# A change to a kernel

A Trainium2 kernel in Tile for eight cores. Each change is traced through the code before it is run; then its result is given, and at the end why.

## The inputs

From the reference program:

~~~python
D_MODEL = 1024
BATCH = 1
SEQ = 512
DEPTH = 1
CHUNK = 64
N_META = 16
D_CONV = D_MODEL // 4
CONV_WIDTH = 31
N_Q_HEADS = 8
N_KV_HEADS = 2
HEAD_DIM = 64
D_ATTN = N_Q_HEADS * HEAD_DIM
D_KV = N_KV_HEADS * HEAD_DIM
WINDOW = 128
N_PREV_CHUNKS = WINDOW // CHUNK - 1
N_HGRN_HEADS = 4
HGRN_DIM = 64
D_HGRN = N_HGRN_HEADS * HGRN_DIM
D_MIX = D_CONV + D_ATTN + D_HGRN
IN_SPLITS = (2 * D_CONV, D_ATTN, D_KV, D_KV, D_HGRN, D_HGRN, D_HGRN, D_HGRN)
D_IN_PROJ = 2 * D_CONV + D_ATTN + 2 * D_KV + 4 * D_HGRN
N_GROUPS = 4
EXPERTS_PER_GROUP = 8
N_EXPERTS = N_GROUPS * EXPERTS_PER_GROUP
TOP_K = 2
D_EXPERT = D_MODEL // 4
EPS = 1e-6
kernel_name = "hymba_chunked_conv_swa_hgrn2_hmoe"
_drawn_inputs = setup_float32
def setup_float32(seed: int = 0) -> dict:
    key = jax.random.key(0)
    ks = jax.random.split(key, 24)
    def n(k, shape, scale):
        return scale * jax.random.normal(k, shape, jnp.float32)
    return {
        "x": n(ks[0], (BATCH, SEQ, D_MODEL), 1.0),
        "meta_tokens": n(ks[1], (N_META, D_MODEL), 1.0),
        "mix_norm": 1.0 + n(ks[2], (DEPTH, D_MODEL), 0.02),
        "w_in": n(ks[3], (DEPTH, D_MODEL, D_IN_PROJ), D_MODEL ** -0.5),
        "conv_dw_w": n(ks[4], (DEPTH, CONV_WIDTH, D_CONV), CONV_WIDTH ** -0.5),
        "conv_dw_b": n(ks[5], (DEPTH, D_CONV), 0.02),
        "conv_ln_g": 1.0 + n(ks[6], (DEPTH, D_CONV), 0.02),
        "conv_ln_b": n(ks[7], (DEPTH, D_CONV), 0.02),
        "attn_sinks": n(ks[8], (DEPTH, N_Q_HEADS), 0.5),
        "hgrn_lb_logits": n(ks[9], (DEPTH, D_HGRN), 0.5),
        "hgrn_norm_g": 1.0 + n(ks[10], (DEPTH, D_HGRN), 0.02),
        "w_out": n(ks[11], (DEPTH, D_MIX, D_MODEL), D_MIX ** -0.5),
        "ffn_norm": 1.0 + n(ks[12], (DEPTH, D_MODEL), 0.02),
        "w_router_group": n(ks[13], (DEPTH, D_MODEL, N_GROUPS), D_MODEL ** -0.5),
        "b_router_group": n(ks[14], (DEPTH, N_GROUPS), 0.01),
        "w_router_expert": n(ks[15], (DEPTH, D_MODEL, N_EXPERTS), D_MODEL ** -0.5),
        "b_router_expert": n(ks[16], (DEPTH, N_EXPERTS), 0.01),
        "w_exp_gate": n(ks[17], (DEPTH, N_EXPERTS, D_MODEL, D_EXPERT), D_MODEL ** -0.5),
        "w_exp_up": n(ks[18], (DEPTH, N_EXPERTS, D_MODEL, D_EXPERT), D_MODEL ** -0.5),
        "w_exp_down": n(ks[19], (DEPTH, N_EXPERTS, D_EXPERT, D_MODEL), D_EXPERT ** -0.5),
        "final_norm": 1.0 + n(ks[20], (D_MODEL,), 0.02),
    }
def setup_float32(seed=0):
    import zlib
    import numpy as np
    out = dict(_drawn_inputs(seed))
    spreads = {}
    factors = {'conv_ln_g': 9.369,
     'conv_ln_b': 3.949,
     'attn_sinks': 15.319,
     'hgrn_norm_g': 11.845,
     'b_router_group': 11.442,
     'b_router_expert': 12.745,
     'final_norm': 8.67,
     'ffn_norm': 2.673}
    for name, (base, spread) in spreads.items():
        noise = np.random.default_rng([zlib.crc32(name.encode()), seed]).standard_normal(out[name].shape)
        drawn = base * np.exp(spread * noise) if base else spread * noise
        out[name] = __import__('jax').numpy.asarray(drawn.astype(out[name].dtype))
    for name, factor in factors.items():
        out[name] = (out[name] * factor).astype(out[name].dtype)
    return out
def setup_inputs():
    return {k: jnp.asarray(v).astype(jnp.bfloat16) for k, v in setup_float32(0).items()}
~~~

## The kernel

This version passes the check below. Parts that the changes do not touch are left out, as marked.

~~~python
import numpy as np
import ml_dtypes
import concourse.tile as tile
import concourse.bass as bass
from concourse import mybir
BF = mybir.dt.bfloat16
F32 = mybir.dt.float32
I32 = mybir.dt.int32
U8 = mybir.dt.uint8
ALU = mybir.AluOpType
AF = mybir.ActivationFunctionType
AX = mybir.AxisListType
G8 = [list(range(8))]
EPS = 1e-6
C = 96
# ... lines 16 to 18 left out
def _consts():
    bf = ml_dtypes.bfloat16
    r = np.arange(128)
    ident = np.eye(128)
# ... lines 23 to 31 left out
    dist = np.full((128, 4, 208), 1.0e9, np.float32)
    for j in range(4):
        for rr in range(128):
            qc = 2 * j + rr // 64
            qpos = 16 + 128 * j + rr
            kk = 128 * j - 64 + np.arange(192)
# ... lines 38 to 41 left out
    masks = np.zeros((128, 6, 128), np.uint8)
    for li, m in enumerate((0, 1, 2, 4, 8, 16)):
# ... lines 44 to 53 left out
def kernel(tc, ins, outs):
# ... lines 55 to 59 left out
    eye_d = nc.inline_tensor(np.eye(8, dtype=np.float32), name="eye_const")
    slope_d = nc.inline_tensor(np.array([[-8.0 * 2.0 ** -(i + 1)] for i in range(8)], np.float32), name="slope_const")
    V, S, P, T = nc.vector, nc.scalar, nc.gpsimd, nc.tensor
    def dbg(name, ap):
# ... lines 64 to 71 stand in the diff
            return pp.tile([128, n], dt, name=name, tag="b", bufs=4)
        def ph(name):
            return pp.tile([128, 2, 512], F32, name=name, tag="h", bufs=2)
        pid = nc.sync.partition_id()
        oth = pid + 1 - 2 * (pid % 2)
        half = pid // 2
        quad = pid // 4
        D_ = nc.sync.dma_start
        xt = st([128, 5, 1024], BF, "xt")
        x = ins["x"]
        for a in range(4):
            S.dma_start(out=xt[:, a, :], in_=x[0, a * 128:(a + 1) * 128, :])
        S.dma_start(out=xt[0:16, 4, :], in_=ins["meta_tokens"][:, :])
        NCB = 128 * 3 + 32 + C + 64
        cb = st([128, NCB], BF, "cb")
        D_(out=cb[:], in_=cb_d[:, :])
        ident, lt, pqb, i4 = cb[:, 0:128], cb[:, 128:256], cb[:, 256:384], cb[:, 384:416]
        iota1 = cb[:, 416:416 + C]
# ... lines 90 to 95 stand in the diff
            D_(out=wt[:, :, col0:col0 + n], in_=w_in[0, :, bass.ds(start, n)].rearrange("(k p) c -> p k c", p=128))
        ldw(0, 64, half * 64 + 1280)
        ldw(64, 64, half * 64 + 1536)
        ldw(128, 32, pid * 32 + 256)
        ldw(160, 32, pid * 32)
        ldw(192, 32, pid * 32 + 1792)
        ldw(224, 32, oth * 32 + 1792)
        ldw(256, 32, pid * 32 + 2048)
        ldw(288, 64, quad * 64 + 1152)
        ldw(352, 64, pid * 64 + 512)
# ... lines 106 to 109 left out
        D_(out=cwn[0:7], in_=cdw[0, 0:28, bass.ds(pid * 32, 32)].rearrange("(m j) c -> m j c", j=4))
        D_(out=cwn[7:8, 0:3, :], in_=cdw[0, 28:31, bass.ds(pid * 32, 32)].rearrange("(m j) c -> m j c", m=1))
        masks = st([128, 6, 128], U8, "masks")
        D_(out=masks[:], in_=mask_d[:, :].rearrange("p (l t) -> p l t", l=6))
        dist = st([128, 4, 208], F32, "dist")
        D_(out=dist[:], in_=dist_d[:, :].rearrange("p (j t) -> p j t", j=4))
        oh8 = st([128, 8], F32, "oh8")
        D_(out=oh8[:], in_=eye_d[bass.ds(pid, 1), :].to_broadcast([128, 8]))
        slope = st([128, 1], F32, "slope")
        D_(out=slope[:], in_=slope_d[bass.ds(pid, 1), :].to_broadcast([128, 1]))
        sink_b = st([128, 1], BF, "sink_b")
        D_(out=sink_b[:], in_=ins["attn_sinks"][0:1, bass.ds(pid, 1)].to_broadcast([128, 1]))
        ngb = st([128, 32], BF, "ngb")
        D_(out=ngb[:], in_=ins["hgrn_norm_g"][0:1, bass.ds(pid * 32, 32)].to_broadcast([128, 32]))
        cvb = st([64, 3, 256], BF, "cvb")
        D_(out=cvb[:, 0, :], in_=ins["conv_dw_b"][0:1, :].to_broadcast([64, 256]))
        D_(out=cvb[:, 1, :], in_=ins["conv_ln_g"][0:1, :].to_broadcast([64, 256]))
        D_(out=cvb[:, 2, :], in_=ins["conv_ln_b"][0:1, :].to_broadcast([64, 256]))
        wo = st([128, 8, 1024], BF, "wo")
        w_out = ins["w_out"]
        D_(out=wo[:, 0:2, :], in_=w_out[0, 0:256, :].rearrange("(k p) n -> p k n", p=128))
        for r in range(8):
# ... lines 132 to 140 stand in the diff
            D_(out=gffn[32 * q:32 * q + 32, :], in_=ins["ffn_norm"][0:1, cs].to_broadcast([32, 256]))
            D_(out=gfin[32 * q:32 * q + 32, :], in_=ins["final_norm"][cs].rearrange("(o d) -> o d", o=1).to_broadcast([32, 256]))
# ... lines 143 to 171 stand in the diff
        P.memset(pTp[:], 0.0)
        pTm = st([128, 512], BF, "pTm")
        P.memset(pTm[:], 0.0)
        Hs = st([128, 2, 544], BF, "Hs")
        P.memset(Hs[:], 0.0)
        identf = st([128, 128], F32, "identf")
        V.tensor_copy(identf[:], ident)
        pqf = st([128, 128], F32, "pqf")
        P.tensor_copy(pqf[:], pqb)
        xTb = st([128, 8, 528], BF, "xTb")
        gmp = pb("gmp", 8, BF)
        T.transpose(gmp[:, 0:8], gm8[:], ident[0:8, 0:8])
# ... lines 184 to 209 stand in the diff
        rsp = ph("rsp")
        for (b, c0, a, n) in ((0, 0, 4, 16), (0, 16, 0, 128), (0, 144, 1, 128), (1, 0, 2, 128), (1, 128, 3, 128)):
            T.matmul(rsp[:, b, c0:c0 + n], rst[:, a:a + 1].to_broadcast([128, 128]), identf[:, 0:n], start=True, stop=True)
        rsH = st([128, 272], F32, "rsH")
        S.activation(rsH[0:64, :], rsp[0:64, 0, 0:272], AF.Copy, scale=0.5)
# ... lines 215 to 236 stand in the diff
        projH(pq_, 0, 64, False, True)
        uf = st([128, 272], F32, "uf")
        V.tensor_mul(uf[:], pf[:, 0:272], rsH[:])
        tf = st([128, 272], F32, "tf")
        S.activation(tf[:], uf[:], AF.Tanh)
        f = st([128, 272], F32, "f")
        V.tensor_scalar(f[:], tf[:], 0.5, 0.5, ALU.mult, ALU.add)
        kk = st([128, 272], F32, "kk")
        V.tensor_scalar(kk[:], tf[:], -0.5, 0.5, ALU.mult, ALU.add)
# ... lines 246 to 253 left out
        while m < 256:
            nb = 256 // (2 * m)
            fv = Fs[m].rearrange("p (n h) -> p n h", h=2)
# ... lines 257 to 260 left out
        Km = st([128, 16], F32, "Km")
# ... lines 262 to 264 left out
        while m < 16:
            nb = 16 // (2 * m)
            kv = Km[:].rearrange("p (n h m) -> p n h m", h=2, m=m)
            fv = Fm.rearrange("p (n h) -> p n h", h=2)
# ... lines 269 to 275 left out
        P.tensor_copy(Fsh[64:128, :], Fs[256][0:64, :])
        P.tensor_scalar(Km[64:128, :], Km[64:128, :], Fsh[64:128, :], None, ALU.mult)
        def small_level(li, kt, qt):
            pl = ph("pl")
            for H in range(2):
                hs = slice(64 * H, 64 * H + 64)
                for b2 in range(2):
# ... lines 283 to 302 stand in the diff
                    hs = slice(64 * H, 64 * H + 64)
                    if m == 32:
                        for b2 in range(2):
                            for i in (0, 2):
                                c = b2 * 128 + i * 32
                                T.matmul(pl[32 * i:32 * i + 32, H, b2 * 32:b2 * 32 + 32], K[hs, c:c + 32], Q[hs, c + 32:c + 64], start=True, stop=True, tile_position=(64 * H, 32 * i))
                    elif m == 64:
                        for b2 in range(2):
# ... lines 311 to 341 stand in the diff
        V.tensor_copy(cw[:], cwp[:, 0:8])
        cwd = st([128, 8, 32], BF, "cwd")
        for m in range(8):
            V.tensor_scalar(cwd[:, m, :], i4, cw[:, m:m + 1], None, ALU.mult)
        pC = pb("pC")
# ... lines 347 to 351 left out
        for H in range(2):
            c0 = 0 if H == 0 else 16
            V.tensor_mul(uC[64 * H:64 * H + 64, c0:], pC[64 * H:64 * H + 64, c0:272], rsH[64 * H:64 * H + 64, c0:])
            rows = slice(64 * H + 32, 64 * H + 64)
            S.activation(tC[rows, c0:], uC[64 * H:64 * H + 32, c0:], AF.Tanh)
            V.scalar_tensor_tensor(hC[rows, c0:], tC[rows, c0:], 1.0, uC[rows, c0:], ALU.add, ALU.mult)
            S.copy(chl[rows, 0, c0:], hC[rows, c0:])
            V.tensor_sub(chl[rows, 1, c0:], hC[rows, c0:], chl[rows, 0, c0:])
            for j in range(4):
# ... lines 361 to 366 stand in the diff
            for h in range(2):
                for m in range(8):
                    lv = Hs[:, h, 4 * m + b:4 * m + b + 509:4]
                    T.matmul(pcv[:, b * 32:b * 32 + 32], lv, cwd[:, m, :], start=(i == 0), stop=(i == 15))
                    i += 1
        csend = st([128, 4, 32], F32, "csend")
        V.tensor_copy(csend[:].rearrange("p b c -> p (b c)"), pcv[:, 0:128])
        crecv = st([64, 8, 32], F32, "crecv")
# ... lines 375 to 439 stand in the diff
        for j in range(4):
            T.transpose(pT[:, j * 128:(j + 1) * 128], pr[:, j, 64:192], ident)
            if j > 0:
                T.transpose(pT2[64:128, j * 128:(j + 1) * 128], pr[:, j, 0:64], ident, tile_position=(0, 64))
            T.transpose(pT2[0:16, j * 128:(j + 1) * 128], pr[:, j, 192:208], ident, tile_position=(0, 0))
        S.copy(pTs[:], pT[:])
# ... lines 446 to 448 left out
        po = pb("po")
        for j in range(4):
            sl = slice(j * 128, (j + 1) * 128)
            T.matmul(po[0:64, sl], vb[:, j, :], pTs[:, sl], start=True, stop=False)
            if j > 0:
                T.matmul(po[0:64, sl], vb[:, j - 1, :], pTp[:, sl], start=False, stop=False)
            T.matmul(po[0:64, sl], vb[:, 4, :], pTm[:, sl], start=False, stop=True)
        S.copy(asend[:], po[0:64, :])
        dbg("asend", asend[:])
        Ya = st([128, 4, 64], BF, "Ya")
        with tc.collective(replica_groups=G8, shared_outs=[Ya[:]], sems=1) as cc:
            inc = cc.remote_dma_broadcast_einops(Ya[:], asend[:], remote_sem=cc.sems[0], rearrange="R (c p) (S t) -> S (R p) c t", sizes=dict(c=4, t=64))
            cc.wait_inc(cc.sems[0], inc, acquire=[Ya[:]])
# ... lines 462 to 474 stand in the diff
        S.activation(osq[:], oh[:, 0:256], AF.Square)
        hr = st([128, 4], F32, "hr")
        V.tensor_reduce(hr[:], osq[:].rearrange("p (b e) -> p b e", b=4), AX.X, ALU.add)
        V.tensor_scalar(hr[:], hr[:], 1.0 / 64, EPS, ALU.mult, ALU.add)
        P.tensor_tensor(hr[:], hr[:], negh[:, 0:4], ALU.pow)
        V.tensor_tensor(gg[:], gg[:], hr[:].unsqueeze(2).to_broadcast([128, 4, 32]), ALU.mult)
        yh = st([128, 4, 32], F32, "yh")
        V.tensor_tensor(yh[:], gg[:], oh[:, 0:256].rearrange("p (b e) -> p b e", b=4)[:, :, 0:32], ALU.mult)
        dbg("yh", yh[:].rearrange("p b e -> p (b e)"))
        yb = st([128, 4, 2, 32], BF, "yb")
        S.copy(yb[:, :, 0, :], yh[:])
        V.tensor_sub(yb[:, :, 1, :], yh[:], yb[:, :, 0, :])
        pyt = pb("pyt", 512, BF)
        for tb in range(4):
            T.transpose(pyt[0:64, tb * 128:(tb + 1) * 128], yb[:, tb].rearrange("p h e -> p (h e)"), ident)
        hsend = st([64, 512], BF, "hsend")
        V.tensor_copy(hsend[:], pyt[0:64, :])
        Yh = st([128, 4, 64], BF, "Yh")
# ... lines 493 to 498 stand in the diff
        z = st([64, 256], F32, "z")
        V.tensor_add(z[:], crecv[:].rearrange("p r c -> p (r c)"), cvf[:, 0, :])
        bst = st([64, 6], F32, "bst")
# ... lines 502 to 505 left out
        V.tensor_scalar(rv[:], mv[:, 1:2], EPS, None, ALU.add)
        P.tensor_tensor(rv[:], rv[:], negh[0:64, 0:1], ALU.pow)
        V.tensor_scalar(z[:], z[:], mv[:, 0:1], rv[:], ALU.subtract, ALU.mult)
# ... lines 509 to 517 left out
        for h_ in range(2):
# ... lines 519 to 536 left out
        jk = st([128, 256], F32, "jk")
        jk2 = st([128, 256], F32, "jk2")
        def rowscale(hj, name, n):
            s_ = st([128, n], F32, "s_" + name)
            for i, hp in enumerate(hj):
                if i == 0:
                    S.activation(jk[:], hp, AF.Square, accum_out=s_[:, i:i + 1])
                else:
                    V.scalar_tensor_tensor(jk2[:], hp, 1.0, hp, ALU.mult, ALU.mult, accum_out=s_[:, i:i + 1])
            pS = pb("ps_" + name, 64)
            T.matmul(pS[:, 0:n], pqf[:], s_[:], start=True, stop=True)
            r_ = st([128, n], F32, "r_" + name)
# ... lines 549 to 568 stand in the diff
                    T.transpose(xtp[:, (fb * 2 + j) * 128:(fb * 2 + j + 1) * 128], src[:, j, fb * 128:(fb + 1) * 128], ident)
            for fb in range(2):
                (S.copy if fb == 0 else V.tensor_copy)(xT[:, 2 * hl + fb].rearrange("p q j t -> p j q t"),
# ... lines 572 to 584 stand in the diff
        pen = st([64, 4], F32, "pen")
        V.tensor_scalar(pen[:], lg[:, 0:4], gmx[:], -1.0e30, ALU.is_lt, ALU.mult)
        ngm = st([64, 1], F32, "ngm")
        V.tensor_scalar(ngm[:], gmx[:], -1.0, None, ALU.mult)
        eg = st([64, 4], F32, "eg")
        gs = st([64, 1], F32, "gs")
        S.activation(eg[:], lg[:, 0:4], AF.Exp, bias=ngm[:], accum_out=gs[:])
        le = st([64, 32], F32, "le")
        V.tensor_tensor(le[:].rearrange("p (g e) -> p g e", g=4), lg[:, 4:36].rearrange("p (g e) -> p g e", g=4),
# ... lines 594 to 603 left out
        V.scalar_tensor_tensor(dn[:], e2[:], 1.0, gs[:], ALU.add, ALU.mult)
        V.reciprocal(dn[:], dn[:])
        ms2 = st([64, 32], F32, "ms2")
        V.tensor_scalar(ms2[:], le[:], top[:, 1:2], dn[:], ALU.is_ge, ALU.mult)
        cs_ = st([64, 32], BF, "cs_")
        V.tensor_mul(cs_[:], ee[:], ms2[:])
        dbg("comb", ee[:])
        cw8 = st([128, 4, 32], BF, "cw8")
# ... lines 612 to 617 stand in the diff
        V.tensor_reduce(w[:], wsel[:], AX.X, ALU.add)
        mk = st([128, 16], BF, "mk")
        V.tensor_scalar(mk[:], w[:], 0.0, None, ALU.is_gt)
        pc = pb("pc", 64)
        T.matmul(pc[:, 0:16], lt, mk[:], start=True, stop=False, skip_group_check=True)
        for s_ in range(1, 4):
            T.matmul(pc[:, 4 * s_:16], ones_b[:], mk[:, 0:16 - 4 * s_], start=False, stop=(s_ == 3), skip_group_check=True)
        pos = st([128, 16], F32, "pos")
        V.scalar_tensor_tensor(pos[:], pc[:, 0:16], 1.0, mk[:], ALU.add, ALU.mult)
# ... lines 627 to 629 left out
        NS = 4 * C
        sel = st([128, 4, NS], BF, "sel")
        XgT = st([128, 8, NS], BF, "XgT")
        cT = st([128, 3, 4, 128], BF, "cT")
        wsl = st([128, 3], F32, "wsl")
        Yg = st([128, 3, 1024], BF, "Yg")
        act = st([128, 4, 2, C], BF, "act")
        tg = st([128, 4, 2 * C], F32, "tg")
        sgl = st([128, 4, 2 * C], F32, "sgl")
        part = st([128, 4, 1024], BF, "part")
# ... lines 640 to 647 left out
        for gp in range(2):
            for k in range(8):
                pg = pb("pg")
                for a in range(4):
                    lv = X[:, (k // 2) * 2 + a % 2, (a // 2) * 256 + (k % 2) * 128:(a // 2) * 256 + (k % 2) * 128 + 128]
# ... lines 653 to 679 left out
        pws = pb("pws", 64)
# ... lines 681 to 684 left out
        for i in range(3):
            pt = pb("pct2", 512, BF)
            for a in range(4):
# ... lines 688 to 697 stand in the diff
                    for n in range(2):
                        pq2 = pb("pq2")
                        for i in range(3):
                            T.matmul(pq2[:], cT[:, i, a, :], Yg[:, i, n * 512:(n + 1) * 512], start=(i == 0), stop=(i == 2))
                        evac(part[:, a, n * 512:(n + 1) * 512], pq2[:])
                incs.append(cc.remote_dma_broadcast_einops(Z[j][:].rearrange("p a f -> p (a f)"), part[:, 2 * j:2 * j + 2, :].rearrange("p a f -> p (a f)"),
                                                           remote_sem=cc.sems[j], rearrange="R (S p) f -> S (R p) f"))
            incs2 = []
            for j in range(2):
                cc.wait_inc(cc.sems[j], incs[j], acquire=[Z[j][:]])
                pz = pb("pz", 256)
                for q_ in range(4):
                    for a2 in range(2):
                        T.matmul(pz[32 * q_:32 * q_ + 32, :], sa[:, a2, :], Z[j][:, a2, q_ * 256:(q_ + 1) * 256], start=(a2 == 0), stop=(a2 == 1), tile_position=(0, 32 * q_), skip_group_check=True)
# ... lines 712 to 720 stand in the diff
                        in_=fin[j][16 * r:16 * r + 16].rearrange("p (q a) f -> p q a f", a=2))
~~~

## The check

Each version is built for the chip and then run in the instruction-level simulator with its race detector on. The run must end, and the outputs must be finite and agree with the reference within bounds. A version can fail by a data race, a semaphore race, a deadlock, NaN or inf, wrong values, a read of memory that it has not written, or a refusal by the build. The simulator fills memory that was never written with NaN and refuses most reads of bytes that still belong to an earlier tile. Tile gives a tile its slot at its first write; tiles of one tag take their slots in the order in which the code first writes them, while other ready work may be reordered; a deadlock over slots is found when the kernel is built. The race detector takes semaphore waits and drains, with what follows from them, as order. Queue order serves between TensorE's matmuls and transposes, except in the row-tile case below; on another engine it does not order a compute instruction's write after an earlier compute instruction's read, whatever the distance. It also counts as data races, when nothing orders them, two engines on one PSUM bank and 32-partition quadrant, reads included; two matmuls from different row tiles of one tiling mode into one bank and quadrant; and two Pool instructions in which different Q7 cores both read or both write the same 16 partitions, the cores being counted from each operand's start partition. A wait on an engine's compute instruction covers its earlier compute instructions. Most reads of SBUF or PSUM bytes last written under another tensor's name are refused, padding included.

## Change 1, to the kernel above

~~~diff
--- before.py
+++ after.py
@@ -64,8 +64,8 @@
         if DBG is not None:
             DBG(nc, name, ap)
     with tc.sbuf_pool(name="sb", bufs=1) as sb, tc.psum_pool(name="ps", bufs=1) as pp:
-        shared = {"X": "s1", "xTb": "s1", "part": "s2", "whi": "s2", "XgT": "s3", "xt": "s3", "Yg": "s4", "wt": "s4", "Z0": "s5", "wlo": "s5",
-                  "tg": "s6", "dist": "s6", "sgl": "s7", "sm": "s7", "sqv": "s8", "E256": "s8", "sqj": "s9", "xn": "s9"}
+        shared = {"X": "s1", "fin_": "s1", "xTb": "s1", "part": "s2", "whi": "s2", "XgT": "s3", "xt": "s3", "Yg": "s4", "wt": "s4", "Z0": "s5", "wlo": "s5",
+                  "tg": "s6", "dist": "s6", "sgl": "s7", "sm": "s7", "jk": "s9", "sqj": "s9"}
         def st(shape, dt, name):
             return sb.tile(shape, dt, name=name, tag=shared.get(name, name))
         def pb(name, n=512, dt=F32):
@@ -90,6 +90,8 @@
         sa = cb[:, 416 + C:480 + C].rearrange("p (a t) -> p a t", a=2)
         gm8 = st([8, 128], BF, "gm8")
         D_(out=gm8[:], in_=ins["mix_norm"][0, :].rearrange("(k p) -> k p", p=128))
+        gf8 = st([8, 128], BF, "gf8")
+        D_(out=gf8[:], in_=ins["ffn_norm"][0, :].rearrange("(k p) -> k p", p=128))
         w_in = ins["w_in"]
         wt = st([128, 8, 480], BF, "wt")
         def ldw(col0, n, start):
@@ -132,9 +134,23 @@
             D_(out=wo[16 * r:16 * r + 16, 2:6, :], in_=w_out[0, 256 + 64 * r:320 + 64 * r, :].rearrange("(c p) n -> p c n", p=16))
         for r in range(8):
             D_(out=wo[16 * r:16 * r + 16, 6:8, :], in_=w_out[0, 768 + 32 * r:800 + 32 * r, :].rearrange("(c p) n -> p c n", p=16))
+        wgu = st([128, 4, 8, 512], BF, "wgu")
+        wdn = st([128, 4, 2, 1024], BF, "wdn")
+        def load_expert(g, after=None):
+            if after is not None:
+                P.tensor_copy(wgu[0:1, g, 0, 0:1], after)
+                P.tensor_copy(wgu[0:1, g, 0, 256:257], after)
+                P.tensor_copy(wdn[0:1, g, 0, 0:1], after)
+            D_(out=wgu[:, g, :, 0:256], in_=ins["w_exp_gate"][0, bass.ds(pid + 8 * g, 1), :, :].rearrange("e (k p) f -> p (e k) f", p=128))
+            D_(out=wgu[:, g, :, 256:512], in_=ins["w_exp_up"][0, bass.ds(pid + 8 * g, 1), :, :].rearrange("e (k p) f -> p (e k) f", p=128))
+            D_(out=wdn[:, g], in_=ins["w_exp_down"][0, bass.ds(pid + 8 * g, 1), :, :].rearrange("e (k p) f -> p (e k) f", p=128))
+        load_expert(0)
         x_own = st([128, 2, 256], BF, "x_own")
         gffn = st([128, 256], BF, "gffn")
         gfin = st([128, 256], BF, "gfin")
+        wr = st([128, 8, 36], BF, "wr")
+        D_(out=wr[:, :, 0:4], in_=ins["w_router_group"][0].rearrange("(k p) e -> p k e", p=128))
+        D_(out=wr[:, :, 4:36], in_=ins["w_router_expert"][0].rearrange("(k p) e -> p k e", p=128))
         for q in range(4):
             cs = slice(256 * q, 256 * q + 256)
             D_(out=x_own[32 * q:32 * q + 32, :, :], in_=x[0, bass.ds(pid * 64, 64), cs].rearrange("(j t) f -> t j f", j=2))
@@ -143,29 +159,33 @@
         rb_b = st([64, 36], BF, "rb_b")
         D_(out=rb_b[:, 0:4], in_=ins["b_router_group"][0:1, :].to_broadcast([64, 4]))
         D_(out=rb_b[:, 4:36], in_=ins["b_router_expert"][0:1, :].to_broadcast([64, 32]))
-        wr = st([128, 8, 36], BF, "wr")
-        D_(out=wr[:, :, 0:4], in_=ins["w_router_group"][0].rearrange("(k p) e -> p k e", p=128))
-        D_(out=wr[:, :, 4:36], in_=ins["w_router_expert"][0].rearrange("(k p) e -> p k e", p=128))
-        wgu = st([128, 4, 8, 512], BF, "wgu")
-        wdn = st([128, 4, 2, 1024], BF, "wdn")
-        for g in range(4):
-            D_(out=wgu[:, g, :, 0:256], in_=ins["w_exp_gate"][0, bass.ds(pid + 8 * g, 1), :, :].rearrange("e (k p) f -> p (e k) f", p=128))
-            D_(out=wgu[:, g, :, 256:512], in_=ins["w_exp_up"][0, bass.ds(pid + 8 * g, 1), :, :].rearrange("e (k p) f -> p (e k) f", p=128))
-            D_(out=wdn[:, g], in_=ins["w_exp_down"][0, bass.ds(pid + 8 * g, 1), :, :].rearrange("e (k p) f -> p (e k) f", p=128))
+        load_expert(1)
         ones_b = st([128, 128], BF, "ones_b")
         V.memset(ones_b[:], 1.0)
         negh = st([128, 5], F32, "negh")
         V.memset(negh[:], -0.5)
         ss = st([128, 5], F32, "ss")
         V.memset(ss[:], 1.0)
-        AT = st([128, 4, 128], F32, "AT")
-        P.memset(AT[:], 0.0)
+        warm = st([128, 512], BF, "warm")
+        V.memset(warm[:], 0.0)
+        wps = ph("wps")
+        for i in range(9):
+            T.matmul(wps[:, 0, :], ones_b[:], warm[:], start=True, stop=True)
+        ATh = st([128, 4, 128], BF, "ATh")
+        ATl = st([128, 4, 128], BF, "ATl")
+        P.memset(ATh[:], 0.0)
+        P.memset(ATl[:], 0.0)
         D = st([128, 4, 32], F32, "D")
         P.memset(D[:], 0.0)
-        EM = st([128, 512], F32, "EM")
-        P.memset(EM[:], 0.0)
+        EMh = st([128, 512], BF, "EMh")
+        EMl = st([128, 512], BF, "EMl")
+        P.memset(EMh[:], 0.0)
+        P.memset(EMl[:], 0.0)
         iv = st([128, 5, 64], F32, "iv")
-        P.memset(iv[:, 4, :], 0.0)
+        ivh = st([128, 5, 64], BF, "ivh")
+        ivl = st([128, 5, 64], BF, "ivl")
+        P.memset(ivh[:, 4, :], 0.0)
+        P.memset(ivl[:, 4, :], 0.0)
         vb = st([128, 5, 64], BF, "vb")
         P.memset(vb[:, 4, :], 0.0)
         pTp = st([128, 512], BF, "pTp")
@@ -184,26 +204,22 @@
         gmix = st([128, 8], F32, "gmix")
         V.tensor_copy(gmix[:], gmp[:, 0:8])
         sqj = st([128, 1024], BF, "sqj")
-        sqv = st([128, 1024], BF, "sqv")
-        for k in range(8):
-            xp = pb("xp", 528, BF)
-            T.transpose(xp[:, 0:16], xt[0:16, 4, k * 128:(k + 1) * 128], ident[0:16, 0:16])
-            for a in range(4):
-                T.transpose(xp[:, 16 + a * 128:144 + a * 128], xt[:, a, k * 128:(k + 1) * 128], ident)
-            (V.tensor_copy if k % 2 == 0 else S.copy)(xTb[:, k, :], xp[:])
-        for a in range(5):
+        for a in (0, 1, 2, 3, 4):
             M = 128 if a < 4 else 16
-            if a in (0, 2, 4):
-                S.activation(sqj[0:M], xt[0:M, a, :], AF.Square, accum_out=ss[0:M, a:a + 1])
-            else:
-                V.scalar_tensor_tensor(sqv[0:M], xt[0:M, a, :], 1.0, xt[0:M, a, :], ALU.mult, ALU.mult, accum_out=ss[0:M, a:a + 1])
+            c0 = 16 + 128 * a if a < 4 else 0
+            xp = pb("xp", 1024, BF)
+            for k in range(8):
+                T.transpose(xp[:, k * M:(k + 1) * M], xt[0:M, a, k * 128:(k + 1) * 128], ident[0:M, 0:M])
+            V.tensor_copy(xTb[:, :, c0:c0 + M], xp[:, 0:8 * M].rearrange("p (k t) -> p k t", k=8))
+            S.activation(sqj[0:M], xt[0:M, a, :], AF.Square, accum_out=ss[0:M, a:a + 1])
         whi = st([128, 8, 480], BF, "whi")
         wlo = st([128, 8, 288], BF, "wlo")
-        for (c0, c1, l1) in ((0, 128, 128), (128, 480, 288)):
+        def scale_w(c0, c1, l1, eng):
             for k in range(8):
                 V.tensor_scalar(whi[:, k, c0:c1], wt[:, k, c0:c1], gmix[:, k:k + 1], None, ALU.mult)
             for k in range(8):
-                V.scalar_tensor_tensor(wlo[:, k, c0:l1], wt[:, k, c0:l1], gmix[:, k:k + 1], whi[:, k, c0:l1], ALU.mult, ALU.subtract)
+                eng.scalar_tensor_tensor(wlo[:, k, c0:l1], wt[:, k, c0:l1], gmix[:, k:k + 1], whi[:, k, c0:l1], ALU.mult, ALU.subtract)
+        scale_w(0, 128, 128, V)
         V.tensor_scalar(ss[:], ss[:], 1.0 / 1024, EPS, ALU.mult, ALU.add)
         rst = st([128, 5], F32, "rst")
         P.tensor_tensor(rst[:], ss[:], negh[:], ALU.pow)
@@ -215,22 +231,21 @@
         S.activation(rsH[64:128, 0:16], rsp[64:128, 0, 0:16], AF.Copy, scale=0.5)
         S.activation(rsH[64:128, 16:272], rsp[64:128, 1, 0:256], AF.Copy, scale=0.5)
         rsF = st([128, 528], F32, "rsF")
-        V.tensor_copy(rsF[:, 0:272], rsp[:, 0, 0:272])
-        V.tensor_copy(rsF[:, 272:528], rsp[:, 1, 0:256])
+        S.copy(rsF[64:128, 0:272], rsp[64:128, 0, 0:272])
+        S.copy(rsF[64:128, 272:528], rsp[64:128, 1, 0:256])
+        scale_w(128, 480, 288, V)
         def projH(pt, c0, c1, meta_dup, tok_only):
             n = c1 - c0
-            for H in range(2):
-                i = 0
-                for w_ in (whi, wlo):
-                    for k in range(8):
-                        st_, sp_ = i == 0, i == 15
-                        lo_c = 0 if (H == 0 and not tok_only) else 16 + 256 * H
-                        hi_c = 272 + 256 * H
-                        d0 = 0 if (H == 0 and not tok_only) else 16
-                        T.matmul(pt[64 * H:64 * H + n, d0:272], w_[:, k, c0:c1], xTb[:, k, lo_c:hi_c], start=st_, stop=sp_, tile_position=(0, 64 * H), skip_group_check=True)
-                        if meta_dup and H == 1:
-                            T.matmul(pt[64:64 + n, 0:16], w_[:, k, c0:c1], xTb[:, k, 0:16], start=False, stop=sp_, tile_position=(0, 64), skip_group_check=True)
-                        i += 1
+            i = 0
+            for w_ in (whi, wlo):
+                for k in range(8):
+                    for H in range(2):
+                        m0 = H == 0 and not tok_only
+                        T.matmul(pt[64 * H:64 * H + n, 0 if m0 else 16:272], w_[:, k, c0:c1], xTb[:, k, 0 if m0 else 16 + 256 * H:272 + 256 * H],
+                                 start=(i == 0), stop=(i == 15), tile_position=(0, 64 * H), skip_group_check=True)
+                    if meta_dup:
+                        T.matmul(pt[64:64 + n, 0:16], w_[:, k, c0:c1], xTb[:, k, 0:16], start=False, stop=(i == 15), tile_position=(0, 64), skip_group_check=True)
+                    i += 1
         pf = pb("pf")
         projH(pf, 64, 128, True, False)
         pq_ = pb("pq")
@@ -283,20 +298,29 @@
                     for i in range(4):
                         c = b2 * 128 + i * 32
                         T.matmul(pl[32 * i:32 * i + 32, H, b2 * 32:b2 * 32 + 32], kt[hs, c:c + 32], qt[hs, c:c + 32], start=True, stop=True, tile_position=(64 * H, 32 * i))
-            V.copy_predicated(D[:].rearrange("p (h b) t -> p h (b t)", h=2), masks[:, li, :].rearrange("p (h t) -> p h t", h=2), pl[:, :, 0:64])
-        Q = st([128, 256], F32, "Q")
-        K = st([128, 256], F32, "K")
-        E128 = st([128, 2, 128], F32, "E128")
-        E256 = st([128, 2, 256], F32, "E256")
+            return lambda: V.copy_predicated(D[:].rearrange("p (h b) t -> p h (b t)", h=2), masks[:, li, :].rearrange("p (h t) -> p h t", h=2), pl[:, :, 0:64])
+        def split(hi_, lo_, src):
+            S.copy(hi_, src)
+            V.tensor_sub(lo_, src, hi_)
+        Qs = [st([128, 256], F32, "Qc%d" % i) for i in range(3)]
+        Ks = [st([128, 256], F32, "Kc%d" % i) for i in range(3)]
+        E128 = [st([128, 2, 128], BF, "E128%d" % i) for i in range(2)]
+        E256 = [st([128, 2, 256], BF, "E256%d" % i) for i in range(2)]
         K2 = st([128, 256], F32, "K2")
-        small_level(0, kk[:, 16:272], q[:])
-        V.tensor_mul(Q[:], q[:], f[:, 16:272])
-        S.copy(K[:], kk[:, 16:272])
-        m = 1
+        late = [small_level(0, kk[:, 16:272], q[:])]
+        V.tensor_mul(Qs[0][:], q[:], f[:, 16:272])
+        Q, K = Qs[0][:], kk[:, 16:272]
+        m, li = 1, 0
         while m <= 128:
             nb = 256 // (2 * m)
             if m <= 16:
-                small_level({1: 1, 2: 2, 4: 3, 8: 4, 16: 5}[m], K[:], Q[:])
+                now = [small_level({1: 1, 2: 2, 4: 3, 8: 4, 16: 5}[m], K, Q)]
+                if m == 16:
+                    def diag():
+                        for i in range(4):
+                            bl = slice(32 * i, 32 * i + 32)
+                            split(ATh[bl, :, bl], ATl[bl, :, bl], D[bl, :, :])
+                    now.append(diag)
             else:
                 pl = ph("pl")
                 for H in range(2):
@@ -311,31 +335,43 @@
                             T.matmul(pl[0:64, H, b2 * 64:b2 * 64 + 64], K[hs, b2 * 128:b2 * 128 + 64], Q[hs, b2 * 128 + 64:b2 * 128 + 128], start=True, stop=True, tile_position=(64 * H, 0))
                     else:
                         T.matmul(pl[:, H, 0:128], K[hs, 0:128], Q[hs, 128:256], start=True, stop=True, tile_position=(64 * H, 0))
-                if m == 32:
-                    for i in (0, 2):
-                        S.copy(AT[32 * i:32 * i + 32, :, 32 * i + 32:32 * i + 64].rearrange("p (h b) t -> p h b t", h=2),
-                               pl[32 * i:32 * i + 32, :, 0:64].rearrange("p h (b t) -> p h b t", b=2))
-                elif m == 64:
-                    S.copy(AT[0:64, :, 64:128].rearrange("p (h b) t -> p h b t", h=2), pl[0:64, :, 0:128].rearrange("p h (b t) -> p h b t", b=2))
-                else:
-                    S.copy(E128[:], pl[:, :, 0:128])
-            qv = Q[:].rearrange("p (n h m) -> p n h m", h=2, m=m)
-            kv = K[:].rearrange("p (n h m) -> p n h m", h=2, m=m)
+                def store(m=m, pl=pl):
+                    if m == 32:
+                        for i in (0, 2):
+                            r_, c_ = slice(32 * i, 32 * i + 32), slice(32 * i + 32, 32 * i + 64)
+                            split(ATh[r_, :, c_].rearrange("p (h b) t -> p h b t", h=2), ATl[r_, :, c_].rearrange("p (h b) t -> p h b t", h=2),
+                                  pl[r_, :, 0:64].rearrange("p h (b t) -> p h b t", b=2))
+                    elif m == 64:
+                        split(ATh[0:64, :, 64:128].rearrange("p (h b) t -> p h b t", h=2), ATl[0:64, :, 64:128].rearrange("p (h b) t -> p h b t", h=2),
+                              pl[0:64, :, 0:128].rearrange("p h (b t) -> p h b t", b=2))
+                    else:
+                        split(E128[0][:], E128[1][:], pl[:, :, 0:128])
+                now = [store]
+            li += 1
+            Qn, Kn = Qs[li % 3][:], Ks[li % 3][:]
+            def vw(ap):
+                return ap.rearrange("p (n h m) -> p n h m", h=2, m=m)
             fv = Fs[m].rearrange("p (n h) -> p n h", h=2)
-            V.tensor_mul(qv[:, :, 1, :], qv[:, :, 1, :], fv[:, :, 0:1].to_broadcast([128, nb, m]))
-            V.tensor_mul(kv[:, :, 0, :], kv[:, :, 0, :], fv[:, :, 1:2].to_broadcast([128, nb, m]))
+            S.copy(vw(Qn)[:, :, 0, :], vw(Q)[:, :, 0, :])
+            V.tensor_mul(vw(Qn)[:, :, 1, :], vw(Q)[:, :, 1, :], fv[:, :, 0:1].to_broadcast([128, nb, m]))
+            V.tensor_mul(vw(Kn)[:, :, 0, :], vw(K)[:, :, 0, :], fv[:, :, 1:2].to_broadcast([128, nb, m]))
+            P.tensor_copy(vw(Kn)[:, :, 1, :], vw(K)[:, :, 1, :])
+            Q, K = Qn, Kn
+            for fn in late:
+                fn()
+            late = now
             m *= 2
         V.tensor_copy(K2[64:128, :], K[0:64, :])
+        pl = ph("plm")
+        T.matmul(pl[0:16, 0, 0:256], Km[0:64, :], Q[0:64, :], start=True, stop=True, tile_position=(0, 0))
+        T.matmul(pl[0:16, 1, 0:256], Km[64:128, :], Q[64:128, :], start=True, stop=True, tile_position=(64, 0))
+        split(EMh[0:16, :].rearrange("p (h t) -> p h t", h=2), EMl[0:16, :].rearrange("p (h t) -> p h t", h=2), pl[0:16, :, 0:256])
+        for fn in late:
+            fn()
         pl = ph("pl256")
         for sb_ in range(2):
             T.matmul(pl[:, sb_, 0:256], K2[64:128, sb_ * 128:sb_ * 128 + 128], Q[64:128, :], start=True, stop=True, tile_position=(64, 0))
-        S.copy(E256[:], pl[:, :, 0:256])
-        pl = ph("plm")
-        T.matmul(pl[0:16, 0, 0:256], Km[0:64, :], Q[0:64, :], start=True, stop=True, tile_position=(0, 0))
-        T.matmul(pl[0:16, 1, 0:256], Km[64:128, :], Q[64:128, :], start=True, stop=True, tile_position=(64, 0))
-        V.tensor_copy(EM[0:16, :].rearrange("p (h t) -> p h t", h=2), pl[0:16, :, 0:256])
-        for i in range(4):
-            (V.tensor_copy if i % 2 == 0 else S.copy)(AT[32 * i:32 * i + 32, :, 32 * i:32 * i + 32], D[32 * i:32 * i + 32, :, :])
+        split(E256[0][:], E256[1][:], pl[:, :, 0:256])
         cwp = pb("cwp", 8, BF)
         T.transpose(cwp[:, 0:8], cwn[:].rearrange("p j c -> p (j c)"), ident[0:8, 0:8])
         cw = st([128, 8], F32, "cw")
@@ -361,6 +397,68 @@
                 eng = P if j == 3 else V
                 d0 = (14 if H == 0 else 286) - j
                 eng.tensor_copy(Hs[32 * j:32 * j + 32, :, d0:d0 + 272 - c0], chl[rows, :, c0:])
+        sk = st([128, 1], F32, "sk")
+        V.tensor_copy(sk[:], sink_b[:])
+        sink8 = st([128, 1], F32, "sink8")
+        V.tensor_scalar(sink8[:], sk[:], 8.0, None, ALU.mult)
+        V.tensor_scalar(dist[:], dist[:], slope[:], None, ALU.mult)
+        pA = pb("pA")
+        pAm = pb("pAm", 64)
+        for k in range(8):
+            T.matmul(pA[:], whi[:, k, 352:480], xTb[:, k, 16:528], start=(k == 0), stop=(k == 7))
+        for k in range(8):
+            T.matmul(pAm[:, 0:16], whi[:, k, 352:480], xTb[:, k, 0:16], start=(k == 0), stop=(k == 7))
+        qa = st([64, 512], BF, "qa")
+        ka = st([64, 528], BF, "ka")
+        S.copy(qa[:], pA[0:64, :])
+        V.tensor_mul(ka[:, 0:512], pA[64:128, :], rsF[64:128, 16:528])
+        V.tensor_mul(ka[:, 512:528], pAm[64:128, 0:16], rsF[64:128, 0:16])
+        gg = st([128, 4, 32], F32, "gg")
+        ug = st([128, 4, 32], F32, "ug")
+        for a in (4, 0, 1, 2, 3):
+            pv = pb("pv")
+            M = 128 if a < 4 else 16
+            c0 = 16 + a * 128 if a < 4 else 0
+            for k in range(8):
+                lv = xTb[:, k, c0:c0 + M]
+                T.matmul(pv[0:M, 0:160], lv, whi[:, k, 192:352], start=(k == 0), stop=(k == 7), skip_group_check=True)
+                if k < 7:
+                    T.matmul(pv[0:M, 0:96], lv, wlo[:, k, 192:288], start=False, stop=False, skip_group_check=True)
+                if k == 6:
+                    T.matmul(pv[0:M, 0:96], xTb[:, 7, c0:c0 + M], wlo[:, 7, 192:288], start=False, stop=False, skip_group_check=True)
+            V.tensor_scalar(iv[0:M, a, :], pv[0:M, 0:64], rst[0:M, a:a + 1], None, ALU.mult)
+            S.activation(ivh[0:M, a, :], pv[0:M, 0:64], AF.Copy, scale=rst[0:M, a:a + 1])
+            P.tensor_sub(ivl[0:M, a, :], iv[0:M, a, :], ivh[0:M, a, :])
+            S.activation(vb[0:M, a, :], pv[0:M, 96:160], AF.Copy, scale=rst[0:M, a:a + 1])
+            if a < 4:
+                V.tensor_scalar(ug[:, a, :], pv[:, 64:96], rst[:, a:a + 1], 0.5, ALU.mult, ALU.mult)
+        S.activation(gg[:], ug[:], AF.Tanh)
+        V.scalar_tensor_tensor(gg[:], gg[:], 1.0, ug[:], ALU.add, ALU.mult)
+        V.tensor_tensor(gg[:], gg[:], ngb[:].unsqueeze(1).to_broadcast([128, 4, 32]), ALU.mult)
+        sm = st([128, 4, 208], F32, "sm")
+        for j in range(4):
+            sp = pb("sp", 208)
+            lo_k = 0 if j == 0 else 128 * j - 64
+            c0 = 64 if j == 0 else 0
+            if j == 0:
+                T.matmul(sp[:, 0:64], qa[:, 0:128], ka[:, 0:64], start=True, stop=True)
+            T.matmul(sp[:, c0:192], qa[:, j * 128:(j + 1) * 128], ka[:, lo_k:128 * j + 128], start=True, stop=True)
+            T.matmul(sp[:, 192:208], qa[:, j * 128:(j + 1) * 128], ka[:, 512:528], start=True, stop=True)
+            V.scalar_tensor_tensor(sm[:, j, :], sp[:, 0:208], rst[:, j:j + 1], dist[:, j, :], ALU.mult, ALU.add)
+        mx = st([128, 4], F32, "mx")
+        V.tensor_reduce(mx[:], sm[:], AX.X, ALU.max)
+        V.tensor_scalar(mx[:], mx[:], sink8[:], -0.125, ALU.max, ALU.mult)
+        pr = st([128, 4, 208], BF, "pr")
+        den = st([128, 4], F32, "den")
+        for j in range(4):
+            S.activation(pr[:, j, :], sm[:, j, :], AF.Exp, bias=mx[:, j:j + 1], scale=0.125, accum_out=den[:, j:j + 1])
+        esk = st([128, 4], F32, "esk")
+        S.activation(esk[:], mx[:], AF.Exp, bias=sk[:])
+        V.tensor_add(den[:], den[:], esk[:])
+        rden = st([128, 4], F32, "rden")
+        V.reciprocal(rden[:], den[:])
+        for j in range(4):
+            V.tensor_scalar(pr[:, j, :], pr[:, j, :], rden[:, j:j + 1], None, ALU.mult)
         pcv = pb("pcv")
         for b in range(4):
             i = 0
@@ -375,65 +473,6 @@
         with tc.collective(replica_groups=G8, shared_outs=[crecv[:]], sems=1) as cc:
             inc = cc.remote_dma_broadcast_einops(crecv[:], csend[:], remote_sem=cc.sems[0], rearrange="R (S p) b c -> S (p b) R c", sizes=dict(b=4))
             cc.wait_inc(cc.sems[0], inc, acquire=[crecv[:]])
-        gg = st([128, 4, 32], F32, "gg")
-        ug = st([128, 4, 32], F32, "ug")
-        for a in (4, 0, 1, 2, 3):
-            pv = pb("pv")
-            M = 128 if a < 4 else 16
-            c0 = 16 + a * 128 if a < 4 else 0
-            for k in range(8):
-                lv = xTb[:, k, c0:c0 + M]
-                T.matmul(pv[0:M, 0:160], lv, whi[:, k, 192:352], start=(k == 0), stop=(k == 7), skip_group_check=True)
-                if k < 7:
-                    T.matmul(pv[0:M, 0:96], lv, wlo[:, k, 192:288], start=False, stop=False, skip_group_check=True)
-                if k == 6:
-                    T.matmul(pv[0:M, 0:96], xTb[:, 7, c0:c0 + M], wlo[:, 7, 192:288], start=False, stop=False, skip_group_check=True)
-            V.tensor_scalar(iv[0:M, a, :], pv[0:M, 0:64], rst[0:M, a:a + 1], None, ALU.mult)
-            S.activation(vb[0:M, a, :], pv[0:M, 96:160], AF.Copy, scale=rst[0:M, a:a + 1])
-            if a < 4:
-                V.tensor_scalar(ug[:, a, :], pv[:, 64:96], rst[:, a:a + 1], 0.5, ALU.mult, ALU.mult)
-        S.activation(gg[:], ug[:], AF.Tanh)
-        V.scalar_tensor_tensor(gg[:], gg[:], 1.0, ug[:], ALU.add, ALU.mult)
-        V.tensor_tensor(gg[:], gg[:], ngb[:].unsqueeze(1).to_broadcast([128, 4, 32]), ALU.mult)
-        sk = st([128, 1], F32, "sk")
-        V.tensor_copy(sk[:], sink_b[:])
-        sink8 = st([128, 1], F32, "sink8")
-        V.tensor_scalar(sink8[:], sk[:], 8.0, None, ALU.mult)
-        pA = pb("pA")
-        pAm = pb("pAm", 64)
-        for k in range(8):
-            T.matmul(pA[:], whi[:, k, 352:480], xTb[:, k, 16:528], start=(k == 0), stop=(k == 7))
-        for k in range(8):
-            T.matmul(pAm[:, 0:16], whi[:, k, 352:480], xTb[:, k, 0:16], start=(k == 0), stop=(k == 7))
-        qa = st([64, 512], BF, "qa")
-        ka = st([64, 528], BF, "ka")
-        V.tensor_mul(qa[:], pA[0:64, :], rsF[0:64, 16:528])
-        V.tensor_mul(ka[:, 0:512], pA[64:128, :], rsF[64:128, 16:528])
-        V.tensor_mul(ka[:, 512:528], pAm[64:128, 0:16], rsF[64:128, 0:16])
-        sm = st([128, 4, 208], F32, "sm")
-        for j in range(4):
-            sp = pb("sp", 208)
-            lo_k = 0 if j == 0 else 128 * j - 64
-            c0 = 64 if j == 0 else 0
-            if j == 0:
-                T.matmul(sp[:, 0:64], qa[:, 0:128], ka[:, 0:64], start=True, stop=True)
-            T.matmul(sp[:, c0:192], qa[:, j * 128:(j + 1) * 128], ka[:, lo_k:128 * j + 128], start=True, stop=True)
-            T.matmul(sp[:, 192:208], qa[:, j * 128:(j + 1) * 128], ka[:, 512:528], start=True, stop=True)
-            V.scalar_tensor_tensor(sm[:, j, :], dist[:, j, :], slope[:], sp[:, 0:208], ALU.mult, ALU.add)
-        mx = st([128, 4], F32, "mx")
-        V.tensor_reduce(mx[:], sm[:], AX.X, ALU.max)
-        V.tensor_scalar(mx[:], mx[:], sink8[:], -0.125, ALU.max, ALU.mult)
-        pr = st([128, 4, 208], BF, "pr")
-        den = st([128, 4], F32, "den")
-        for j in range(4):
-            S.activation(pr[:, j, :], sm[:, j, :], AF.Exp, bias=mx[:, j:j + 1], scale=0.125, accum_out=den[:, j:j + 1])
-        esk = st([128, 4], F32, "esk")
-        S.activation(esk[:], mx[:], AF.Exp, bias=sk[:])
-        V.tensor_add(den[:], den[:], esk[:])
-        rden = st([128, 4], F32, "rden")
-        V.reciprocal(rden[:], den[:])
-        for j in range(4):
-            V.tensor_scalar(pr[:, j, :], pr[:, j, :], rden[:, j:j + 1], None, ALU.mult)
         pT = pb("pT", 512, BF)
         pT2 = pb("pT2", 512, BF)
         pTs = st([128, 512], BF, "pTs")
@@ -462,13 +501,16 @@
         oh = pb("oh")
         for tb in range(4):
             sl = slice(tb * 64, tb * 64 + 64)
-            ops = [(AT[:, tb, :], iv[:, tb, :])]
+            ops = []
+            def three(h_, l_, c_):
+                ops.extend([(h_, ivh[:, c_, :]), (h_, ivl[:, c_, :]), (l_, ivh[:, c_, :])])
+            three(ATh[:, tb, :], ATl[:, tb, :], tb)
+            three(EMh[:, tb * 128:(tb + 1) * 128], EMl[:, tb * 128:(tb + 1) * 128], 4)
             if tb % 2 == 1:
-                ops.append((E128[:, tb // 2, :], iv[:, tb - 1, :]))
+                three(E128[0][:, tb // 2, :], E128[1][:, tb // 2, :], tb - 1)
             if tb >= 2:
                 for s in range(2):
-                    ops.append((E256[:, s, (tb - 2) * 128:(tb - 1) * 128], iv[:, s, :]))
-            ops.append((EM[:, tb * 128:(tb + 1) * 128], iv[:, 4, :]))
+                    three(E256[0][:, s, (tb - 2) * 128:(tb - 1) * 128], E256[1][:, s, (tb - 2) * 128:(tb - 1) * 128], s)
             for i, (l_, r_) in enumerate(ops):
                 T.matmul(oh[:, sl], l_, r_, start=(i == 0), stop=(i == len(ops) - 1))
         osq = st([128, 256], F32, "osq")
@@ -493,6 +535,7 @@
         with tc.collective(replica_groups=G8, shared_outs=[Yh[:]], sems=1) as cc:
             inc = cc.remote_dma_broadcast_einops(Yh[:], hsend[:], remote_sem=cc.sems[0], rearrange="R (c p) (S t) -> S (R p) c t", sizes=dict(c=4, t=64))
             cc.wait_inc(cc.sems[0], inc, acquire=[Yh[:]])
+        load_expert(2, Yh[0:1, 0, 0:1])
         cvf = st([64, 3, 256], F32, "cvf")
         S.copy(cvf[:, 0, :], cvb[:, 0, :])
         S.activation(cvf[:, 1:3, :], cvb[:, 1:3, :], AF.Copy, scale=0.5)
@@ -549,20 +592,41 @@
             V.tensor_scalar(r_[:], pS[:, 0:n], 1.0 / 1024, EPS, ALU.mult, ALU.add)
             P.tensor_tensor(r_[:], r_[:], negh[:, 0:n], ALU.pow)
             return r_
-        r2 = rowscale([h[:, 0, :], h[:, 1, :]], "ffn", 2)
-        xn = st([128, 2, 256], F32, "xn")
+        gfp = pb("gfp", 8, BF)
+        T.transpose(gfp[:, 0:8], gf8[:], ident[0:8, 0:8])
+        gfc = st([128, 8], F32, "gfc")
+        V.tensor_copy(gfc[:], gfp[:, 0:8])
+        wrh = st([128, 8, 36], BF, "wrh")
+        wrf = st([128, 8, 36], F32, "wrf")
+        wrl = st([128, 8, 36], BF, "wrl")
+        V.tensor_tensor(wrf[:], wr[:], gfc[:].unsqueeze(2).to_broadcast([128, 8, 36]), ALU.mult)
+        V.tensor_copy(wrh[:], wrf[:])
+        V.tensor_sub(wrl[:], wrf[:], wrh[:])
+        hh = st([128, 2, 256], BF, "hh")
+        hl_ = st([128, 2, 256], BF, "hl_")
+        S.copy(hh[:], h[:])
+        V.tensor_sub(hl_[:], h[:], hh[:])
+        s2 = st([128, 2], F32, "s2")
+        for j in range(2):
+            S.activation(jk[:], h[:, j, :], AF.Square, accum_out=s2[:, j:j + 1])
+        pS = pb("pS", 64)
+        T.matmul(pS[:, 0:2], pqf[:], s2[:], start=True, stop=True)
+        for j in range(2):
+            T.matmul(pS[32 * j:32 * j + 32, 2:3], pqf[:, 0:32], s2[:, j:j + 1], start=True, stop=True, tile_position=(0, 32 * j), skip_group_check=True)
+        r2 = st([128, 3], F32, "r2")
+        V.memset(r2[:], 1.0)
+        V.tensor_scalar(r2[:, 0:2], pS[:, 0:2], 1.0 / 1024, EPS, ALU.mult, ALU.add)
+        V.tensor_scalar(r2[0:64, 2:3], pS[0:64, 2:3], 1.0 / 1024, EPS, ALU.mult, ALU.add)
+        P.tensor_tensor(r2[:], r2[:], negh[:, 0:3], ALU.pow)
         xs = st([128, 2, 256], BF, "xs")
-        xl = st([128, 2, 256], BF, "xl")
         for j in range(2):
-            V.scalar_tensor_tensor(xn[:, j, :], h[:, j, :], r2[:, j:j + 1], gffn[:], ALU.mult, ALU.mult)
-        S.copy(xs[:], xn[:])
-        V.tensor_sub(xl[:], xn[:], xs[:])
+            V.scalar_tensor_tensor(xs[:, j, :], h[:, j, :], r2[:, j:j + 1], gffn[:], ALU.mult, ALU.mult)
         X = st([128, 8, 512], BF, "X")
         with tc.collective(replica_groups=G8, shared_outs=[X[:]], sems=1) as cc:
             inc = cc.remote_dma_broadcast_einops(X[:], xs[:].rearrange("p j f -> p (j f)"), remote_sem=cc.sems[0], repeat="R (x p) f -> S (R p) x f", sizes=dict(x=8))
             cc.wait_inc(cc.sems[0], inc, acquire=[X[:]])
         xT = st([128, 4, 4, 2, 32], BF, "xT")
-        for hl, src in ((0, xs), (1, xl)):
+        for hl, src in ((0, hh), (1, hl_)):
             xtp = pb("xtp", 512, BF)
             for fb in range(2):
                 for j in range(2):
@@ -572,13 +636,13 @@
                                                        xtp[:, fb * 256:(fb + 1) * 256].rearrange("p (j q t) -> p j q t", j=2, q=4))
         prt = pb("prt", 64)
         i = 0
-        for hl in range(2):
+        for hl, wr_ in ((0, wrh), (0, wrl), (1, wrh)):
             for fb in range(2):
                 for q_ in range(4):
-                    T.matmul(prt[0:64, 0:36], xT[:, 2 * hl + fb, q_].rearrange("p j t -> p (j t)"), wr[:, q_ * 2 + fb, :], start=(i == 0), stop=(i == 15))
+                    T.matmul(prt[0:64, 0:36], xT[:, 2 * hl + fb, q_].rearrange("p j t -> p (j t)"), wr_[:, q_ * 2 + fb, :], start=(i == 0), stop=(i == 23))
                     i += 1
         lg = st([64, 36], F32, "lg")
-        V.tensor_add(lg[:], prt[0:64, 0:36], rb_b[:])
+        V.scalar_tensor_tensor(lg[:], prt[0:64, 0:36], r2[0:64, 2:3], rb_b[:], ALU.mult, ALU.add)
         dbg("lg", lg[:])
         gmx = st([64, 1], F32, "gmx")
         V.tensor_reduce(gmx[:], lg[:, 0:4], AX.X, ALU.max)
@@ -612,6 +676,7 @@
         with tc.collective(replica_groups=G8, shared_outs=[cw8[:]], sems=1) as cc:
             inc = cc.remote_dma_broadcast_einops(cw8[:], cs_[:], remote_sem=cc.sems[0], repeat="R (a p) f -> S (R p) a f", sizes=dict(a=4))
             cc.wait_inc(cc.sems[0], inc, acquire=[cw8[:]])
+        load_expert(3, cw8[0:1, 0, 0:1])
         wsel = st([128, 16, 8], F32, "wsel")
         V.tensor_tensor(wsel[:], cw8[:].rearrange("p a (g c) -> p (a g) c", g=4), oh8[:].unsqueeze(1).to_broadcast([128, 16, 8]), ALU.mult)
         w = st([128, 16], F32, "w")
@@ -688,10 +753,11 @@
                 T.transpose(pt[:, a * 128:(a + 1) * 128], sel[:, a, i * 128:(i + 1) * 128], ident)
             S.activation(cT[:, i].rearrange("p a t -> p (a t)"), pt[:], AF.Copy, scale=wsl[:, i:i + 1])
         Z = [st([128, 2, 1024], BF, "Z%d" % j) for j in range(2)]
-        fin = [st([128, 8, 256], BF, "fin%d" % j) for j in range(2)]
+        fin_ = st([128, 2, 8, 256], BF, "fin_")
+        fin = [fin_[:, j] for j in range(2)]
         fo = [st([128, 256], BF, "fo%d" % j) for j in range(2)]
         h2_ = [st([128, 256], F32, "h2_%d" % j) for j in range(2)]
-        with tc.collective(replica_groups=G8, shared_outs=[Z[0][:], Z[1][:], fin[0][:], fin[1][:]], sems=4) as cc:
+        with tc.collective(replica_groups=G8, shared_outs=[Z[0][:], Z[1][:], fin_[:]], sems=4) as cc:
             incs = []
             for j in range(2):
                 for a in (2 * j, 2 * j + 1):
@@ -712,9 +778,9 @@
                 V.tensor_add(h2_[j][:], pz[:], h[:, j, :])
                 r3 = rowscale([h2_[j][:]], "fin%d" % j, 1)
                 V.scalar_tensor_tensor(fo[j][:], h2_[j][:], r3[:], gfin[:], ALU.mult, ALU.mult)
-                incs2.append(cc.remote_dma_broadcast_einops(fin[j][:], fo[j][:], remote_sem=cc.sems[2 + j], repeat="R (x p) f -> S (R p) x f", sizes=dict(x=8)))
+                incs2.append(cc.remote_dma_broadcast_einops(fin[j], fo[j][:], remote_sem=cc.sems[2 + j], repeat="R (x p) f -> S (R p) x f", sizes=dict(x=8)))
             for j in range(2):
-                cc.wait_inc(cc.sems[2 + j], incs2[j], acquire=[fin[j][:]])
+                cc.wait_inc(cc.sems[2 + j], incs2[j], acquire=[fin[j]])
                 for r in range(8):
                     (nc.sync if r % 2 == 0 else nc.scalar).dma_start(
                         out=outs[0][0][64 * r + 32 * j:64 * r + 32 * j + 32, :].rearrange("(a p) (q f) -> p q a f", a=2, q=4),
~~~

### Trace

**Step 1, hunks in order.**
- Tags: `fin_` joins s1 and `jk` joins s9. `sqv`, `E256` and `xn` leave the table.
- `gf8` is loaded. `load_expert(g, after)` replaces the weight loop: 0 and 1 load early, 2 after `Yh`, 3 after `cw8`. `wr` loads earlier.
- `warm`/`wps` are new. `AT`, `EM` and `iv` become bf16 hi/lo pairs.
- `xp` becomes 1024 wide, one per token block; `scale_w` runs in two calls.
- `rsF` keeps only rows 64:128. `projH` interleaves H.
- Levels: three rotating Q/K buffers, `late` closures, `split`; `plm` before `pl256`.
- Attention scores and the value projection move ahead of the conv collective. `qa` is unscaled and `dist` is pre-multiplied by slope.
- `oh` uses three bf16 products per pair.
- Router: gain folded into `wrh`/`wrl`, tokens `hh`/`hl_`, row scale `r2[:, 2:3]`.
- `fin_` is one tile, with slices in the last collective.

**Step 2, tags.** `s2 = st([128, 2], F32, "s2")` passes through `shared.get(name, name)`, and "s2" is already the tag of `whi` and `part`. Does the single slot break? First writes run `whi`, `s2`, `part`. The last `whi` reads are the `pv` matmuls, long before; `s2` is last read by the two `pS` matmuls, before any write of `part`. Slot size is the maximum, 8192 B from `part`. The accidental alias is a legal sequence with no cycle.

`fin_` is 2·8·256·2 = 8192 B in s1, whose largest tile is `xTb` at 8·528·2 = 8448 B. Order is `xTb`, `X`, `fin_`; `X` is last read in the gather matmuls, before the final collective. Can a peer write `fin_` while `X` is still read? `shared_outs` names `fin_[:]`, and slot release depends on all accessors of `X`; collectives also carry ready signals for which peers wait. `jk` (1024 B) follows `sqj` (2048 B).

**Step 3, space.** Added: Q/K +4096, iv pair +1280, `warm` +1024, router weights +2304, `hh`/`hl_` +2048, `gf8` 256. Removed: separate fin 8192, `jk` 1024, `xl` 1024. `E256` at 2·1024 replaces tag s8 of 2048. Net is about +0.8 KiB plus small columns. The total cannot be formed; growth is small.

**Step 4, transposes and scaling.** For a=0, M=128: `xp[:, k*M:(k+1)*M]` ends at 1024 bf16 = 2048 B, one bank. For a=4, M=16, it uses columns 0:128 and the copy reads `0:8 * M`. Destinations 16+128a through 528, plus 0:16, cover `xTb`. Each transpose uses `ident[0:M, 0:M]`. `scale_w(0,128,...)` precedes `projH(pf, 64, 128, ...)`, and columns 128:480 are written before later readers.

**Step 5, projH bits.** At i=0, H=0 starts on partitions 0:64, then H=1 starts on 64:128, columns 16:272. The Trainium skill's PSUM page says `first_mm` clears bits over the bank times the written quadrants only, so H=1 leaves H=0's bits. The meta matmul then writes columns 0:16 with `start=False` on cleared bits and overwrites; later trips add. At i=15 all stop. Every tile has K=128 and row position 0, so row tiles do not differ.

**Step 6, levels.** `small_level(0)` takes an h slot. At m=1, level 1 takes the second; `late` then drains the first. At m=2 the freed slot is taken. At m=16, `now` holds the predicated copy and then `diag`; both run at the end of m=32, after levels 0–4 were copied, so D is complete. At m=128 `pl` occupies a slot while m=64's store frees the other; `plm` uses that one, is split, then store 128 runs, then `pl256`. Two slots suffice. Do closures capture the wrong `pl`? `def store(m=m, pl=pl)` binds at definition, and each `small_level` call has its own `pl` and `li`.

Rotation: li=1 writes index 1 from `Qs[0]` and `kk`; li=3 writes index 0, the first `Ks[0]` write, reading index 2; li=8 ends at index 2. Both halves of Qn and Kn are written each trip, by S and V, and by V and P, so no unwritten byte is read.

**Step 7, split.** `V.tensor_sub(lo_, src, hi_)` has at most one PSUM input. For `D[bl]` both SBUF inputs start at 32i, the same quadrant. V reads `hi_`, so it follows S's read of the same bank. ATh/ATl zero blocks come from the memsets, EMh/EMl rows 16 up likewise, and `ivh`/`ivl` slot 4 rows 16:128 likewise. `iv[:, 4]` has lost its memset, but its only read is `iv[0:M, a, :]`.

**Step 8, attention.** Is anything still reading `rsF[0:64]`? Among printed lines only `ka`, from rows 64:128. `qa` lacks the query scale, and `rst[:, j:j + 1]` restores it: row p of block j is token 128j+p, the column's token. `dist` already carries slope. `S.copy(qa...)` reads quadrants 0–1 of `pA` and V reads 2–3. `P.tensor_sub` takes only SBUF operands.

The b tag has four slots. `pA` and `pAm` are drained into `qa`/`ka`, and each `pv` and `sp` has its readers directly after; no cycle appears.

**Step 9, oh.** tb=0 has 6 products, tb=1 has 9, tb=3 has 15; `len(ops) - 1` closes each group. `three` is called within the trip that made its `ops`. Dropping lo·lo costs about 2^-16.

**Step 10, gated loads.** `P.tensor_copy(wgu[0:1, g, 0, 0:1], after)` touches the gate range, 256 the up range, and the third copy `wdn`. Each DMA overwrites bytes the copy wrote, so Tile orders write after write. All start at partition 0, hence core 0. `Yh` and `cw8` are acquired before the copies. Expert compute comes after both loads.

**Step 11, router.** `gfc[p,k]` is gain 128k+p, the layout of `wr`. The loop counts 3·2·4 = 24, and stop is at 23. Operand `q_*2+fb` is feature 256q+128fb+p, matching `xT`. For the row scale, `pS[32j+t, 2]` sums `s2[:, j]` over p%32 = t, which is router row 32j+t. Starting column 2 in quadrants 0 and 1 clears bits but not the data in columns 0:2. `r2` rows 64:128 of column 2 hold 1.0 from the memset before the pow.

**Step 12, output.** `fin[j]` has shape [128,8,256]; slicing 16r:16r+16 keeps three dimensions for the rearrange. Reads of `fin_[:, 0]` and remote writes to `fin_[:, 1]` are disjoint. Whether the builder takes a slice of a shared output lies in code not printed. `wps` is written and never read; the later h tile is written by the same engine.

**Step 13, weighing.** No certain fault was found. The riskiest new access is peers' writes to `fin_` over `X`, closed by `shared_outs=[Z[0][:], Z[1][:], fin_[:]]` together with the slot's release after `X`'s last reader; the "s2" name alias comes next and is closed by its order. The forecast is a pass, with some doubt left for slice handling in the collective.

Verdict before the run: it passes the check (chance of passing: 81 in 100).

### Result

The version passed the check.

## Why change 1 passed

A near version deadlocked:

~~~text
concourse.bass_interp.DeadlockException: Deadlock detected!
Tile K2_485 (needed by I-658, InstTensorCopy from kernel.py::364) is waiting for a slot of tag 'K2' (without tag= or offset=, a tile's tag is its name) of pool 'sb' (bufs=1); all of that tag's slots are held by K2_480.
If the tiles on a line above must be live at the same time, raise bufs= for their tag or give some of them another tag.
Core 0, ins I-667, InstMatmult from kernel.py::373 deadlocked waiting for instruction I-658, InstTensorCopy from kernel.py::364 to complete in instruction I-667
[cut]
~~~

From that version to this one:

~~~diff
--- before.py
+++ after.py
@@ -303,6 +303,6 @@
             S.copy(hi_, src)
             V.tensor_sub(lo_, src, hi_)
-        Qs = [st([128, 256], F32, "Q%d" % i) for i in range(3)]
-        Ks = [st([128, 256], F32, "K%d" % i) for i in range(3)]
+        Qs = [st([128, 256], F32, "Qc%d" % i) for i in range(3)]
+        Ks = [st([128, 256], F32, "Kc%d" % i) for i in range(3)]
         E128 = [st([128, 2, 128], BF, "E128%d" % i) for i in range(2)]
         E256 = [st([128, 2, 256], BF, "E256%d" % i) for i in range(2)]
~~~

The rule is in the message and in `st`: a tile's tag is its name unless `shared` gives another, and the pool has `bufs=1`, so two live tiles of one name need one slot. The place nearest to breaking is the three-way rotation beside the older scratch tile `K2 = st([128, 256], F32, "K2")`.

In the near version `"K%d" % i` named `Ks[2]` "K2" as well. The loop runs eight trips (m = 1 to 128), so li ends at 8 and 8 % 3 = 2: the final `K` is `Ks[2]`. `V.tensor_copy(K2[64:128, :], K[0:64, :])` is then the first write of the second tile of tag 'K2' while it reads the first. It needs a slot that frees only after its own read.

The message agrees: K2_485, needed by a tensor copy, waits for the slot held by K2_480. The waiting matmul I-667 is likely a `pl256` one, which reads `K2`. The names "Kc%d" give `Ks[2]` tag "Kc2", so `K2` has its own slot. "Qc%d" changes in the same way; no printed tile is named Q0, Q1 or Q2. Tile found the deadlock while building, so that version gave no program.

The trace in hindsight. The forecast was right, but the trace never tested the K2 name. Step 2 found the "s2" alias by the same rule in `st`, and step 6 found "li=8 ends at index 2", yet neither compared the rotating names with `K2`.

Step 2, "the two `pS` matmuls": three read `s2`, one full and two in the loop.

Step 2's last `X` read, step 10's expert compute and step 11's sum by p%32 rest on left-out lines. The pass settles for the simulator the slice of `fin_` and the "s2" alias, nothing for the chip.

To carry over. When a change adds numbered tiles whose names are built by a format string, write out each name and compare it with every tile name and tag in the pool, above all where one tile's first write reads the other.
